# A change to a kernel

A Trainium2 kernel in raw Bass. Each change is traced through the code before it is run; then its result is given, and at the end why.

## The inputs

From the reference program:

~~~python
D_MODEL = 1024
BATCH = 1
SEQ = 1024
DEPTH = 1
GLA_HEADS = 4
GLA_DK = 128
GLA_DV = 256
GLA_GATE_RANK = 16
GLA_TAU = 16.0
GLA_CHUNK = 64
MLA_HEADS = 8
MLA_Q_RANK = 384
MLA_KV_RANK = 256
MLA_NOPE = 128
MLA_ROPE = 64
MLA_V = 128
ROPE_THETA = 10000.0
ATTN_BLOCK = 128
D_FF = 2816
CONV_WIDTH = 3
DN_ALPHA = (2.0 * DEPTH) ** 0.25
DN_BETA = (8.0 * DEPTH) ** -0.25
LN_EPS = 1e-5
RMS_EPS = 1e-6
IN_SPLITS = (
    GLA_HEADS * GLA_DK,
    GLA_HEADS * GLA_DK,
    GLA_HEADS * GLA_DV,
    GLA_GATE_RANK,
    GLA_HEADS * GLA_DV,
    MLA_Q_RANK,
    MLA_KV_RANK,
    MLA_ROPE,
    D_MODEL,
    D_MODEL,
)
D_IN = sum(IN_SPLITS)
kernel_name = "hybrid_gla_mla_convffn_deepnorm"
_drawn_inputs = setup_inputs
def setup_inputs(seed: int = 0) -> dict:
    key = jax.random.key(seed)
    ks = jax.random.split(key, 24)
    f32 = jnp.float32
    L = DEPTH
    def w(k, shape, fan_in, scale=1.0):
        return jax.random.normal(k, shape, f32) * (scale * fan_in ** -0.5)
    def gain(k, shape):
        return 1.0 + 0.02 * jax.random.normal(k, shape, f32)
    def bias(k, shape):
        return 0.02 * jax.random.normal(k, shape, f32)
    x = jax.random.normal(ks[0], (BATCH, SEQ, D_MODEL), f32)
    offs = jax.random.randint(ks[1], (BATCH, 1), 0, 4096, dtype=jnp.int32)
    positions = (offs + jnp.arange(SEQ, dtype=jnp.int32)[None, :]).astype(jnp.int32)
    return {
        "x": x,
        "positions": positions,
        "w_in": w(ks[2], (L, D_MODEL, D_IN), D_MODEL),
        "gla_w_gate_up": w(ks[3], (L, GLA_GATE_RANK, GLA_HEADS * GLA_DK), GLA_GATE_RANK),
        "gla_b_gate": bias(ks[4], (L, GLA_HEADS * GLA_DK)),
        "gla_norm_g": gain(ks[5], (L, GLA_DV)),
        "w_gla_o": w(ks[6], (L, GLA_HEADS * GLA_DV, D_MODEL), GLA_HEADS * GLA_DV),
        "mla_q_norm_g": gain(ks[7], (L, MLA_Q_RANK)),
        "mla_w_uq": w(ks[8], (L, MLA_Q_RANK, MLA_HEADS * (MLA_NOPE + MLA_ROPE)), MLA_Q_RANK),
        "mla_kv_norm_g": gain(ks[9], (L, MLA_KV_RANK)),
        "mla_w_ukv": w(ks[10], (L, MLA_KV_RANK, MLA_HEADS * (MLA_NOPE + MLA_V)), MLA_KV_RANK),
        "w_mla_o": w(ks[11], (L, MLA_HEADS * MLA_V, D_MODEL), MLA_HEADS * MLA_V),
        "w_out": w(ks[12], (L, D_MODEL, D_MODEL), D_MODEL, DN_BETA),
        "ln1_g": gain(ks[13], (L, D_MODEL)),
        "ln1_b": bias(ks[14], (L, D_MODEL)),
        "w_up": w(ks[15], (L, D_MODEL, 2 * D_FF), D_MODEL),
        "conv_w": w(ks[16], (L, CONV_WIDTH, 2 * D_FF), CONV_WIDTH),
        "conv_b": bias(ks[17], (L, 2 * D_FF)),
        "w_down": w(ks[18], (L, D_FF, D_MODEL), D_FF, DN_BETA),
        "ln2_g": gain(ks[19], (L, D_MODEL)),
        "ln2_b": bias(ks[20], (L, D_MODEL)),
    }
def setup_inputs(seed=0):
    import zlib
    import numpy as np
    out = dict(_drawn_inputs(seed))
    spreads = {}
    factors = {'gla_w_gate_up': 3.326,
     'gla_b_gate': 21.68,
     'gla_norm_g': 43.037,
     'mla_q_norm_g': 8.0,
     'mla_kv_norm_g': 8.0,
     'ln1_b': 2.749,
     'conv_b': 6.995,
     'ln2_g': 8.036,
     'ln2_b': 8.359}
    for name, (base, spread) in spreads.items():
        noise = np.random.default_rng([zlib.crc32(name.encode()), seed]).standard_normal(out[name].shape)
        drawn = base * np.exp(spread * noise) if base else spread * noise
        out[name] = __import__('jax').numpy.asarray(drawn.astype(out[name].dtype))
    for name, factor in factors.items():
        out[name] = (out[name] * factor).astype(out[name].dtype)
    return out
~~~

## The kernel

This version passes the check below. Parts that the changes do not touch are left out, as marked.

~~~python
from contextlib import ExitStack
import concourse.bass as bass
from concourse import mybir
F32 = mybir.dt.float32
F32R = mybir.dt.float32r
I32 = mybir.dt.int32
ALU = mybir.AluOpType
ACT = mybir.ActivationFunctionType
AX = mybir.AxisListType.X
P = 128
HALF = 512
D, S = 1024, 1024
KT, TT = D // P, S // P
GH, DK, DV, RANK, TAU, CHUNK = 4, 128, 256, 16, 16.0, 64
# ... lines 15 to 17 left out
FT = DFF // P
# ... lines 19 to 34 left out
CHUNKS = S // CHUNK
PI = 3.141592653589793
class Chain:
# ... lines 38 to 43 left out
    def wait(self, value=None):
        self.eng.wait_ge(self.sem, self.n if value is None else value)
def block_kernel(nc, x, positions, w_in, gla_w_gate_up, gla_b_gate, gla_norm_g, w_gla_o, mla_q_norm_g,
# ... lines 47 to 49 left out
    with ctx:
# ... lines 51 to 55 left out
        psum = [psum_all[:, i * HALF:(i + 1) * HALF] for i in range(8)]
        class Region:
            def __init__(self, start, size):
                self.at, self.end = start, start + size
            def __call__(self, name, shape, dt=F32):
# ... lines 61 to 63 left out
                t = nc.alloc_sbuf_tensor_at(name, list(shape), dt, offset=self.at)
                self.at += -(-size // 32) * 32
                assert self.at <= self.end, (name, self.at, self.end)
# ... lines 67 to 75 left out
        w_raw = [wreg(f"w_raw{i}", [P, 2048]) for i in range(2)]
# ... lines 77 to 79 left out
        ident = creg("ident", [P, P])
# ... lines 81 to 87 left out
        QK = KT // 2
        areg = Region(A0, 64 * KB)
        xT_hi = areg("xT_hi", [P, KT, S], F32R)
        xT_lo = areg("xT_lo", [P, KT, S], F32R)
        xT_raw = nc.alloc_sbuf_tensor_at("xT_raw", [P, KT, S], F32, offset=A0 + 32 * KB)
# ... lines 93 to 99 stand in the diff
        xs1 = [put(f"xs1_{u}", (P, HALF), 64 + 2 * u) for u in range(2)]
        xs2 = [put(f"xs2_{u}", (P, HALF), 68 + 2 * u) for u in range(2)]
        xp1 = [put(f"xp1_{u}", (P, HALF), 72 + 2 * u) for u in range(2)]
        xp5 = [put(f"xp5_{u}", (P, HALF), 76 + 2 * u) for u in range(2)]
# ... lines 104 to 242 left out
        AR, AL = 5, 6
# ... lines 244 to 259 left out
        win = w_in[0].rearrange("(k p) c -> p k c", p=P)
# ... lines 261 to 264 left out
        def raw(n, k, c):
# ... lines 266 to 271 left out
        for h in range(GH):
            slot(("qk", h), KT, 2 * DK, (0, DK, win[:, :, C_Q + h * DK:C_Q + (h + 1) * DK]),
                 (DK, DK, win[:, :, C_K + h * DK:C_K + (h + 1) * DK]))
            slot(("v", h), KT, DV, (0, DV, win[:, :, C_V + h * DV:C_V + (h + 1) * DV]))
# ... lines 276 to 284 left out
        for j in range(4):
            slot(("mlao", j), KT, 256, (0, 256, w_mla_o[0].rearrange("(k p) c -> p k c", p=P)[:, :, j * 256:(j + 1) * 256]))
        wout = w_out[0].rearrange("(k p) c -> p k c", p=P)
        WOUT = [(th, dh, part) for th in range(2) for dh in range(2) for part in ((1, 0) if th and dh else (0, 1))]
        for j, (th, dh, part) in enumerate(WOUT):
            slot(("wout", j), 4, HALF, (0, HALF, wout[:, 4 * part:4 * part + 4, dh * HALF:(dh + 1) * HALF]))
# ... lines 291 to 293 left out
        NEAR, FAR = slice(0, HALF), slice(HALF, D)
        DN = ("A11", "S1", "A12", "S2", "S4", "S3", "A22")
# ... lines 296 to 301 left out
        def w_part(n, k_no, c0, c, lo=False):
            width = slots[n][2]
            t = (w_lo if lo else w_hi)[wbuf(n)]
            return t[:, k_no * width + c0:k_no * width + c0 + c]
        XPAIRS = 7
# ... lines 307 to 313 stand in the diff
            return (w_lo if lo else w_hi)[b][:, g % 4 * HALF:(g % 4 + 1) * HALF]
        def x_operand(g):
            u = g % 2
            return {"A11": w_raw[u][:, 0:HALF], "A12": w_raw[u][:, HALF:2 * HALF],
                    "A22": w_raw[u][:, 3 * HALF:4 * HALF], "S1": xs1[u][:, :], "S3": xs1[u][:, :],
                    "S2": xs2[u][:, :], "S4": w_raw[u][:, HALF:2 * HALF]}[order(g // 14)[g % 14 // 2]]
        def x_moving(what, j):
            near, far = slice(0, HALF), slice(HALF, S)
            if what in ("A11", "A12", "S4"):
                k, c = {"A11": (j, near), "A12": (QK + j, near), "S4": (QK + j, far)}[what]
                return xT_hi[:, k, c], xT_lo[:, k, c]
            hi, lo = {"S1": (x1_hi, x1_lo), "S2": (x2_hi, x2_lo), "S3": (x3_hi, x3_lo), "A22": (x4_hi, x4_lo)}[what]
            return hi[:, j, :], lo[:, j, :]
        def x_raw(k):
            return (xr11 if k < QK else xr21)[:, k % QK, :]
        PAIRS = FT // 2
        PRODUCTS = 14 * PAIRS
        FIRST = ("A11", "A12", "S1", "S4", "S3", "S2", "A22")
        OTHER = ("A11", "A12", "S1", "S4", "S2", "S3", "A22")
# ... lines 333 to 336 left out
        def ring(g, lo=False):
            b = wbuf(slot_no[("wout", 6)])
            t = (w_lo if lo else w_hi)[b if g % 8 < 4 else 1 - b]
            return t[:, g % 4 * HALF:(g % 4 + 1) * HALF]
        def operand(g):
# ... lines 342 to 344 left out
            return {"A11": w_raw[u][:, 0:HALF], "A12": w_raw[u][:, HALF:2 * HALF],
# ... lines 346 to 350 left out
        def up_bank(u, c):
            return psum[4 * u + c]
# ... lines 353 to 357 left out
        tile_in = [sem(f"tile_in{t}") for t in range(TT)]
        par_landed = sem("par_landed")
        xt_done = sem("xt_done")
# ... lines 361 to 375 left out
        for half in range(2):
            group(("gate", 0, half), "a")
        for half in range(2):
# ... lines 379 to 431 left out
        sm = {n: sem(n) for n in names}
        sig_st = [sem("sig_st0"), sem("sig_st1")]
        ld_in = [sem("ld_in0"), sem("ld_in1")]
        ga_in = [sem("ga_in0"), sem("ga_in1")]
# ... lines 436 to 448 left out
        upg_in, upv_in = [sem("upg_in0"), sem("upg_in1")], [sem("upv_in0"), sem("upv_in1")]
# ... lines 450 to 506 left out
        def xd(what, j):
            return sm["t_dve"], X_DVE.index((what, j)) + 1
        def xa(what, j):
            return sm["t_act"], X_ACT.index((what, j)) + 1
# ... lines 511 to 580 left out
        WD_IN = ((v_out[0], 192), (v_out[1], 160), (v_out[2], 160), (tile_in[7], 80))
        WD_NAMES = ("wd11", "wd12", "wd21", "wd22")
        def wd_in(what, m):
            n = NK * WD_NAMES.index(what) + m
            landed, first = WD_IN[n % 4]
# ... lines 586 to 594 left out
        def _(sp):
# ... lines 596 to 600 left out
            def slot_load(n):
                name, k, c, parts = slots[n]
                if name[0] == "mla":
                    at = 0
                    for what, src in parts:
                        kk = QKT if what == "q" else KVT
                        dst = w_raw[wbuf(n)][:, at * P:(at + kk) * P].rearrange("p (k c) -> p k c", k=kk)
                        sp.dma_start(dst, src).then_inc(w_landed[wbuf(n)], 16)
                        at += kk
                else:
                    for c0, cc, src in parts:
                        sp.dma_start(raw(n, k, c)[:, :, c0:c0 + cc], src).then_inc(w_landed[wbuf(n)], 16)
            def x_load(m, u, second):
                at = w_raw[u][:, second * 2 * HALF:(second + 1) * 2 * HALF].rearrange("p (k c) -> p k c", k=KT)
                c0 = XTILES[2 * (2 * m + u) + second]
                sp.dma_start(at, win[:, :, c0:c0 + P]).then_inc((upv_in if second else upg_in)[u], 16)
            def parameters(part):
                if part == 0:
# ... lines 619 to 624 left out
                with nc.allow_non_contiguous_dma("a few hundred parameters, once"):
                    if part == 1:
                        sp.dma_start(pos_i[:, :], positions[0].rearrange("(t p) -> p t", p=P)).then_inc(par_landed, 16)
                        sp.dma_start(b_gate[:, :], gla_b_gate[0].rearrange("(j p) -> p j", p=P)).then_inc(par_landed, 16)
                        sp.dma_start(norm_g[:, :], gla_norm_g[0].rearrange("(j p) -> p j", p=P)).then_inc(par_landed, 16)
                    if part == 2:
                        sp.dma_start(lat_g[:, 0:QKT], mla_q_norm_g[0].rearrange("(j p) -> p j", p=P)).then_inc(par_landed, 16)
# ... lines 632 to 645 stand in the diff
                if m + 1 < XPAIRS:
                    for u in range(2):
                        sp.wait_ge(*xs_made(m, "S3", u))
                        sp.wait_ge(sm["up_w"], x_place(m, "S4", u) + 1)
                        x_load(m + 1, u, 0)
                    for u in range(2):
                        sp.wait_ge(sm["up_w"], x_place(m, "A22", u) + 1)
                        x_load(m + 1, u, 1)
                if m < 3:
                    parameters(m)
            sp.wait_ge(sm["up_mm"], XPRODUCTS - 8)
            slot_load(0)
            sp.wait_ge(sm["up_w"], XPRODUCTS)
# ... lines 659 to 696 left out
            def up_load(m, u, value):
                i = 2 * m + u
                at = w_raw[u][:, value * 2 * HALF:(value + 1) * 2 * HALF].rearrange("p (k c) -> p k c", k=KT)
                c0 = value * DFF + i * P
                sp.dma_start(at, wup[:, :, c0:c0 + P]).then_inc((upv_in if value else upg_in)[u], 16)
            def f_store(m):
                last = m == PAIRS - 1
                for what, src, landed, made in (("A11", up_g[0][0], f_out[0], 3 if last else 1), ("A22", up_g[1][1], f_rest, 2 if last else 4),
                                                ("A12", up_g[1][0], f_out[1], 4)):
                    sp.wait_ge(sm["f_ok"], 4 * m + made)
                    sp.dma_start(d_f[DN.index(what), m], src[:, :]).then_inc(landed, 16)
                sp.wait_ge(sm["f_sums"], m + 1)
                for what, src, landed in (("S1", f_sum[0], s_out), ("S3", up_g[0][1], f_rest), ("S2", f_sum[1], s_out), ("S4", f_sum[2], s_out)):
                    sp.dma_start(d_f[DN.index(what), m], src[:, :]).then_inc(landed, 16)
            def fa_load(g):
# ... lines 712 to 715 left out
                sp.dma_start(dn_src(g), d_f[p, m]).then_inc(tile_in[dn_load(g) % AR], 16)
            def wd_load(what, m):
                n = NK * WD_NAMES.index(what) + m
                landed, value = wd_in(what, m)
                if n >= 4:
                    sp.wait_ge(landed, value - 16)
                dst = {"wd11": wd11, "wd12": wd12, "wd21": wd21, "wd22": wd22}[what][m]
                q, c = {"wd11": (0, NEAR), "wd12": (0, FAR), "wd21": (1, NEAR), "wd22": (1, FAR)}[what]
                sp.dma_start(dst[:, :], wdq[q][:, m, c]).then_inc(landed, 16)
# ... lines 725 to 757 left out
            for m in range(PAIRS):
                if m + 1 < PAIRS:
                    for u in range(2):
                        sp.wait_ge(*s_made(m, "S3", u))
                        sp.wait_ge(sm["up_w"], XPRODUCTS + place(m, "S4", u) + 1)
# ... lines 763 to 767 left out
                if m + 1 < PAIRS:
                    for u in range(2):
                        sp.wait_ge(sm["up_w"], XPRODUCTS + 14 * m + 13 + u)
# ... lines 771 to 774 left out
            sp.wait_ge(sm["up_mm"], XPRODUCTS + place(PAIRS - 1, "A12", 1) + 1)
# ... lines 776 to 782 left out
            sp.wait_ge(sm["up_mm"], XPRODUCTS + place(PAIRS - 1, "S1", 1) + 1)
# ... lines 784 to 786 left out
            sp.wait_ge(sm["up_mm"], XPRODUCTS + place(PAIRS - 1, "S2", 1) + 1)
# ... lines 788 to 790 left out
            sp.wait_ge(sm["up_mm"], XPRODUCTS + place(PAIRS - 1, "S3", 1) + 1)
# ... lines 792 to 795 left out
            sp.wait_ge(sm["up_mm"], DN0)
# ... lines 797 to 819 left out
            sp.dma_start(out[0, 7 * P:8 * P, HALF:D], z[7][:, HALF:D]).then_inc(sm["out_stored"], 16)
        @block.gpsimd
        def _(pool):
# ... lines 823 to 846 left out
            def x_low(g):
                pool.wait_ge(sm["up_hi"], g + 1)
                nc.gpsimd.tensor_tensor(x_ring(g, True), x_operand(g), x_ring(g).bitcast(F32), ALU.subtract).then_inc(sm["up_w"], 1)
# ... lines 850 to 854 left out
            def x_s24(m, u):
# ... lines 856 to 858 left out
                pool.wait_ge(sm["up_w"], x_place(m, "A12", u) + 1)
                x_sum(w_raw[u][:, HALF:2 * HALF], w_raw[u][:, HALF:2 * HALF], xs2[u][:, :], ALU.subtract)
            def x_s3(m, u):
                pool.wait_ge(sm["up_w"], x_place(m, "S1", u) + 1)
# ... lines 863 to 875 left out
            for m in range(1, XPAIRS):
# ... lines 877 to 888 left out
                if m == 2:
                    for j in range(QK):
                        pool.wait_ge(*xa("b12_hi", j))
                        nc.gpsimd.tensor_tensor(xT_lo[:, j, HALF:], xT_raw[:, j, HALF:], xT_hi[:, j, HALF:].bitcast(F32), ALU.subtract).then_inc(sm["t_pool"], 1)
            def split_part(n, part, parts):
# ... lines 894 to 898 left out
                if part == 0:
                    pool.wait_ge(w_landed[b], landed_value[n])
                    if n >= down0 and n < down0 + 2:
                        pool.wait_ge(sm["up_mm"], XPRODUCTS + (PRODUCTS - 4 if n == down0 else PRODUCTS))
                    elif n >= 2:
                        pool.wait_ge(*used_at(n - 2))
                    else:
                        pool.wait_ge(sm["up_mm"], XPRODUCTS if n else XPRODUCTS - 10)
# ... lines 907 to 961 left out
            for n in range(mla0 + MH + 1, down0):
# ... lines 963 to 965 left out
                for part in range(parts):
                    split_part(n, part, parts)
            def up_low(g):
                pool.wait_ge(sm["up_hi"], XPRODUCTS + g + 1)
                nc.gpsimd.tensor_tensor(ring(g, True), operand(g), ring(g).bitcast(F32), ALU.subtract).then_inc(sm["up_w"], 1)
            def w_sum(dst, a, b, op):
                nc.gpsimd.tensor_tensor(dst[:, :], a, b, op).then_inc(sm["s_ok"], 1)
            def s1_sum(m, u):
                pool.wait_ge(upv_in[u], 16 * (XPAIRS + m + 1))
                w_sum(s1_sb[u], w_raw[u][:, 2 * HALF:3 * HALF], w_raw[u][:, 3 * HALF:4 * HALF], ALU.add)
            def s24_sums(m, u):
                pool.wait_ge(*s_made(m, "S1", u))
                w_sum(s2_sb[u], s1_sb[u][:, :], w_raw[u][:, 0:HALF], ALU.subtract)
                pool.wait_ge(*s_made(m, "S2", u))
                pool.wait_ge(sm["up_w"], XPRODUCTS + place(m, "A12", u) + 1)
                w_sum(s4_sb[u], w_raw[u][:, HALF:2 * HALF], s2_sb[u][:, :], ALU.subtract)
            def s3_sum(m, u):
# ... lines 983 to 989 stand in the diff
            for u in range(2):
                s24_sums(0, u)
            for u in range(2):
                up_low(place(0, "S1", u))
# ... lines 994 to 1014 left out
        def _(pe):
            def free(kind):
                p = earlier[gid[kind]]
                if p is not None:
                    pe.wait_ge(*ev_at[p])
            def split3(out_ap, terms, start=True, stop=True, more=False):
                for i, (ah, al, bh, bl) in enumerate(terms):
                    pe.matmul(out_ap, ah, bh, start=start and i == 0, stop=False, skip_group_check=more)
                    pe.matmul(out_ap, ah, bl, start=False, stop=False, skip_group_check=more)
                    last = pe.matmul(out_ap, al, bh, start=False, stop=stop and i == len(terms) - 1, skip_group_check=more)
# ... lines 1025 to 1029 left out
            def feature_group(kind, name, c0, c, half):
# ... lines 1031 to 1033 left out
                split3(bank(kind)[0:c, :], [(w_part(n, k, c0, c), w_part(n, k, c0, c, True), xT_hi[:, k, hs], xT_lo[:, k, hs])
                                            for k in range(KT)]).then_inc(mm, 1)
            def qk_group(h, j):
                feature_group(("qk", h, j), ("qk", h), j // 2 * P, P, j % 2)
            def v_group(h, j):
# ... lines 1039 to 1041 left out
                for i in range(2):
                    t = 2 * j + i
                    last = split3(bank(kind)[:, i * DV:(i + 1) * DV],
                                  [(xT_hi[:, k, t * P:(t + 1) * P], xT_lo[:, k, t * P:(t + 1) * P],
                                    w_part(n, k, 0, DV), w_part(n, k, 0, DV, True)) for k in range(KT)])
                last.then_inc(mm, 1)
            def transposes(kind, srcs):
                free(kind)
                for i, s_ap in enumerate(srcs):
                    last = pe.transpose(bank(kind)[:, i * P:(i + 1) * P], s_ap, ident[:, :])
                last.then_inc(mm, 1)
# ... lines 1053 to 1058 left out
            def att_part(h, t):
# ... lines 1060 to 1063 left out
                c = slice(t * P, (t + 1) * P)
# ... lines 1065 to 1067 left out
                pe.transpose(psum[7][:, 0:P], k[:, t, 1:3, :], ident[:, :]).then_inc(sm["att_mm"], 1)
# ... lines 1069 to 1077 left out
                if t > 0:
                    pe.matmul(psum[5][:, 0:DV], q_all[h % 2][:, t, 0:2, :], state[:, :], start=False, stop=True)
                pe.wait_ge(sm["kst_ok"], i + 1)
                pe.matmul(psum[6][:, 0:DV], kst[i % 2][:, :], v_tok[:, t, :], start=True, stop=True).then_inc(sm["ou_mm"], 1)
# ... lines 1082 to 1091 stand in the diff
                last.then_inc(xt_done, 1)
            UP_BANK = {"A11": 0, "A12": 0, "S1": 1, "S4": 1, "S2": 3, "S3": 2, "A22": 2}
            def x_product(m, what, u, js=range(QK)):
                g = x_place(m, what, u)
                wh, wl = x_ring(g), x_ring(g, True)
                pe.wait_ge(sm["up_w"], g + 1)
                last = split3(up_bank(u, UP_BANK[what]),
                              [(wh[:, j * P:(j + 1) * P], wl[:, j * P:(j + 1) * P], *x_moving(what, j)) for j in js],
# ... lines 1100 to 1125 stand in the diff
            x_product(0, "A12", 1)
            for m in range(XPAIRS):
                for what in order(m):
                    for u in range(2):
                        if m == 0 and what in ("A11", "A12"):
                            continue
                        if what == "A11":
                            pe.wait_ge(*x_out(m - 1, "C11", u))
                        if what == "A12":
                            pe.wait_ge(sm["snap"], 4 * m + u + 1)
                        if what == "S1":
                            pe.wait_ge(*(x_out(m - 1, "C12", u) if m else xd("t1_lo", QK - 1)))
                        if what == "S4":
                            pe.wait_ge(sm["snap"], 4 * m + u + 3)
                            if m == 0:
                                pe.wait_ge(*xd("b22_lo", QK - 1))
                        if what == "S3":
                            pe.wait_ge(*(x_out(m - 1, "C21", u) if m else xd("t2_lo", u)))
                        if what == "S2":
                            pe.wait_ge(*(x_out(m - 1, "C22", u) if m else xd("t2_lo", QK - 1)))
                        if what == "A22":
                            if m == 0:
                                pe.wait_ge(*xd("t4_lo", QK - 1))
                            pe.wait_ge(*xu_made(m, "c22", u))
                        x_product(m, what, u)
            last_m = XPAIRS - 1
# ... lines 1152 to 1159 left out
            for k in range(4):
                last = pe.transpose(psum[7][:, k * 2 * FT:(k + 1) * 2 * FT], cw_rows[:, k, :], ident[0:2 * FT, 0:2 * FT])
            last.then_inc(sm["par_mm"], 1)
# ... lines 1163 to 1165 left out
            for half in range(2):
                kind = ("krT", half)
                free(kind)
                for i in range(4):
                    t = 4 * half + i
                    last = pe.transpose(bank(kind)[:, i * 96:(i + 1) * 96], rk_kr[:, t * P:(t + 1) * P], ident[0:96, 0:96])
                last.then_inc(mm, 1)
# ... lines 1173 to 1219 left out
            def o3_transposes(half):
                pe.wait_ge(sm["o_scaled"], GH + half)
                for vt in range(2):
                    if half:
                        pe.wait_ge(sm["o3_ev"], vt + 1)
                    for i in range(4):
                        last = pe.transpose(psum[6 + vt][:, i * P:(i + 1) * P], o_tok[1][:, 4 * half + i, vt * P:(vt + 1) * P], ident[:, :])
                    last.then_inc(sm["o3_mm"], 1)
# ... lines 1228 to 1292 left out
            def scores(s):
# ... lines 1294 to 1305 left out
                for c0 in range(0, w, HALF):
# ... lines 1307 to 1312 left out
                    last = pe.matmul(o, qrA[h % 2][:, q], kB[:, c], start=False, stop=True)
                last.then_inc(sm["s_mm"], 1)
            def probs_t(s):
                h, qb = block_at(s)
                pe.wait_ge(sm["p_norm"], s + 1)
                for g in range(1 if qb < 4 else 2):
# ... lines 1319 to 1321 left out
                    for kb in range(4 * g, min(qb + 1, 4 * g + 4)):
                        last = pe.transpose(psum[4 + tg % 2][:, (kb - 4 * g) * P:(kb - 4 * g + 1) * P],
                                            p_sb[s % 3][:, kb * P:(kb + 1) * P], ident[:, :])
                    last.then_inc(sm["t_mm"], 1)
            def values(s):
# ... lines 1327 to 1335 left out
                for kb in range(4 * sb + 4):
# ... lines 1337 to 1339 left out
                    last = pe.matmul(psum[6][:, c], vl[:, kb, :], pT_hi[:, kb, c], start=False, stop=kb == 4 * sb + 3)
# ... lines 1341 to 1370 left out
            for i, g in enumerate(MO_ORDER):
# ... lines 1372 to 1376 left out
                ks = [KT - 1] if g < 3 else [0, 1, 2, 3, 4, 6, 5, 7]
                split3(mo_bank(i), mo_terms(g, ks), start=g >= 3, more=g < 3).then_inc(sm["mo_mm"], 1)
            def rows_t(half, k, bk):
                for j in range(4):
                    last = pe.transpose(psum[bk][:, j * P:(j + 1) * P], h_tok[:, 4 * half + j, k * P:(k + 1) * P], ident[:, :])
                last.then_inc(sm["hT_mm"], 1)
            for j, (th, dh, part) in enumerate(WOUT):
# ... lines 1384 to 1391 left out
                for t in range(4 * th, 4 * th + 4):
# ... lines 1393 to 1396 left out
                    last = split3(psum[4 * (1 - dh) + t % 4],
# ... lines 1398 to 1413 left out
            def product(m, what, u, js=range(QK)):
                g = place(m, what, u)
                bh, bl = moving(what)
                wh, wl = ring(g), ring(g, True)
                pe.wait_ge(sm["up_w"], XPRODUCTS + g + 1)
                last = split3(up_bank(u, UP_BANK[what]),
# ... lines 1420 to 1472 left out
            def down(g, t):
# ... lines 1474 to 1482 left out
                hi, lo = fa[g % AL]
                c = slice(t * P, (t + 1) * P)
                last = split3(psum[bk], [(hi[:, c], lo[:, c], ring(PRODUCTS + g), ring(PRODUCTS + g, True))],
# ... lines 1486 to 1509 left out
        def _(ve):
# ... lines 1511 to 1627 left out
            def gate_scan(h, first):
                b, cs = gb_b[h % 2], range(CHUNKS // 2) if first else range(CHUNKS // 2, CHUNKS)
# ... lines 1630 to 1676 left out
            def o_norm(h):
# ... lines 1678 to 1683 left out
                for part in range(parts):
                    ts = slice(part * n, (part + 1) * n)
                    o = o_tok[h % 2][:, ts, :]
                    V.tensor_tensor(o, o, rs[h % 2][:, ts].unsqueeze(2).broadcast_to((P, n, DV)), ALU.mult).then_inc(sm["o_scaled"], 1)
# ... lines 1688 to 1721 left out
            ve.wait_ge(sm["up_mm"], XPRODUCTS)
# ... lines 1723 to 1782 left out
            for j in range(4):
                half, vt = divmod(j, 2)
                hs = slice(half * HALF, (half + 1) * HALF)
# ... lines 1786 to 1796 left out
                                       ALU.mult, ALU.subtract).then_inc(sm["c_low"], 1)
            for i in range(16):
                f, half = divmod(i, 2)
                ve.wait_ge(mm, gid[("go", i)] + 1)
                if i >= 2:
                    ve.wait_ge(m_out[i % 2], 16 * (i // 2))
                op(V.tensor_tensor(bank(("go", i)), bank(("go", i)), part_sb[8 * half + f][:, :], ALU.add))
                ve.wait_ge(ga_in[i % 2], 16 * (i // 2 + 1))
                V.tensor_tensor(m_st[i % 2][:, :], bank(("go", i)), ga_st[i % 2][:, :], ALU.mult).then_inc(ev_v, 1)
                if i in (7, 9, 11, 13):
                    c_low((i - 7) // 2)
                if i == 14:
                    c_low(4)
            def pj_low(h, j):
                u = 4 * (h - 1) + j
                ve.wait_ge(sm["pj_hi"], u + 1)
                dst, hs = (qT, kT)[j // 2][h % 2], slice(j % 2 * HALF, (j % 2 + 1) * HALF)
# ... lines 1814 to 1889 left out
            ve.wait_ge(sm["vd2"], KT + 1)
# ... lines 1891 to 1923 left out
            def rows_low(k):
                lo, hi = (b11_lo, b11_hi) if k < QK else (b21_lo, b21_hi)
                ve.wait_ge(*act_made("h_hi" if k < QK else "r21", k))
                split_lo(lo[:, k % QK, :], psum[k % QK], hi[:, k % QK, :]).then_inc(sm["t_dve"], 1)
# ... lines 1928 to 2015 left out
            def taps(dst, out_ap, b0, half, fcol):
                c0 = b0 * HALF + half * HALF
                lo = 1 if half == 0 else 0
                op(V.scalar_tensor_tensor(dst[:, lo:HALF], psum_all[:, c0 + lo - 1:c0 + HALF - 1], cw[:, 1, fcol:fcol + 1],
                                          dst[:, lo:HALF], ALU.mult, ALU.add))
                lo = 2 if half == 0 else 0
# ... lines 2022 to 2062 left out
            def add_u2(m, u):
                ve.wait_ge(sm["up_mm"], XPRODUCTS + place(m, "S2", u) + 1)
                ve.wait_ge(sm["snap"], 4 * XPAIRS + 4 * m + u + 3)
                V.tensor_tensor(u2_sb[u][:, :], up_bank(u, 3), p1_sb[u][:, :], ALU.add).then_inc(sm["u_sum"], 1)
                ve.wait_ge(*u_made(m, "u2", u))
                V.tensor_tensor(up_bank(u, 1), up_bank(u, 1), u2_sb[u][:, :], ALU.add).then_inc(sm["u_sum"], 1)
            def add_u3(m, u):
                ve.wait_ge(sm["up_mm"], XPRODUCTS + place(m, "S3", u) + 1)
                op(V.tensor_tensor(up_bank(u, 2), up_bank(u, 2), u2_sb[u][:, :], ALU.add))
                V.tensor_tensor(up_bank(u, 3), up_bank(u, 2), p5_sb[u][:, :], ALU.add).then_inc(sm["u_sum"], 1)
# ... lines 2073 to 2075 left out
            def wd_low(g):
                ve.wait_ge(sm["up_hi"], DN0 + g + 1)
# ... lines 2078 to 2162 left out
            def evict(what, t):
                p = DN.index(what)
                n = 4 * p + t + 1
                if what == "S3":
                    ve.wait_ge(sm["snap"], S3_SNAP + t + 1)
# ... lines 2168 to 2170 left out
                rows = {"A11": ((t, FAR), (4 + t, NEAR), (4 + t, FAR)), "S1": ((t, FAR), (4 + t, FAR)), "A12": ((t, NEAR),),
# ... lines 2172 to 2174 left out
                else:
                    ve.wait_ge(sm["up_mm"], DN0 + (p + 1) * NK)
# ... lines 2177 to 2237 left out
        def _(ac):
# ... lines 2239 to 2241 left out
                sc.done(ins)
                sc.wait()
            def x_high(g):
                m, k, u = g // 14, g % 14 // 2, g % 2
# ... lines 2246 to 2252 stand in the diff
                    ac.wait_ge(*xs_made(m, order(m)[k], u))
                A.copy(x_ring(g), x_operand(g)).then_inc(sm["up_hi"], 1)
            def x_near(k):
                ac.wait_ge(xt_done, k + 1)
                A.copy(xT_hi[:, k, 0:HALF], psum[X_BANK[k]]).then_inc(sm["t_act"], 1)
            def x_copy(k):
                ac.wait_ge(*xd("lo", k))
                A.copy(x_raw(k), psum[X_BANK[k]]).then_inc(sm["t_act"], 1)
            def x_r12(j):
                ac.wait_ge(xt_done, KT + 1 + X_ORDER.index(j))
                A.copy(xT_raw[:, j, HALF:], psum[T1_BANK[j]]).then_inc(sm["t_act"], 1)
            def x_b22(j):
                ac.wait_ge(xt_done, KT + 1 + X_ORDER.index(QK + j))
                A.copy(xT_hi[:, QK + j, HALF:], psum[T2_BANK[j]]).then_inc(sm["t_act"], 1)
            def x_t1(j):
                ac.wait_ge(*xd("t1", j))
                A.copy(x1_hi[:, j, :], psum[T1_BANK[j]]).then_inc(sm["t_act"], 1)
            def x_t3(j):
                ac.wait_ge(*xd("t3", j))
                A.copy(x3_hi[:, j, :], psum[T2_BANK[j]]).then_inc(sm["t_act"], 1)
            def x_t2(j):
                ac.wait_ge(*xd("t4", j))
                A.copy(x2_hi[:, j, :], psum[T2_BANK[j]]).then_inc(sm["t_act"], 1)
            def x_t4(j):
                ac.wait_ge(*xd("t4", j))
                A.copy(x4_hi[:, j, :], xr4[:, j, :]).then_inc(sm["t_act"], 1)
            def x_b12(j):
                ac.wait_ge(*xd("t3", j))
                A.copy(xT_hi[:, j, HALF:], xT_raw[:, j, HALF:]).then_inc(sm["t_act"], 1)
            def x_snap1(m, u):
                if m:
                    ac.wait_ge(*xu_made(m - 1, "c22", u))
                ac.wait_ge(sm["up_mm"], 14 * m + u + 1)
                A.copy(xp1[u][:, :], up_bank(u, 0)).then_inc(sm["snap"], 1)
            def x_snap5(m, u):
                if m:
                    ac.wait_ge(*xu_made(m - 1, "c22", u))
                ac.wait_ge(sm["up_mm"], 14 * m + 5 + u)
                A.copy(xp5[u][:, :], up_bank(u, 1)).then_inc(sm["snap"], 1)
            def x_evict(m, what, u):
                if what == "C11":
                    ac.wait_ge(sm["up_mm"], x_place(m, "A12", u) + 1)
                elif what == "C21":
                    ac.wait_ge(sm["up_mm"], x_place(m, "A22", u) + 1)
# ... lines 2297 to 2301 left out
                src = up_bank(u, {"C11": 0, "C12": 1, "C21": 2, "C22": 3}[what])
                tile = 2 * (2 * m + u) + (what in ("C21", "C22"))
                if tile < 24:
                    A.activation(x_st[n % 2][:, :], src, ACT.Sigmoid if tile < 16 else ACT.Silu).then_inc(sm["x_ev"], 1)
                else:
                    A.copy(x_st[n % 2][:, :], src).then_inc(sm["x_ev"], 1)
                ac.wait_ge(sm["x_ev"], n + 1)
# ... lines 2309 to 2320 stand in the diff
            x_copy(4)
            x_copy(5)
            x_high(3)
            x_snap1(0, 0)
            x_snap1(0, 1)
# ... lines 2326 to 2331 left out
            x_high(4)
            x_high(5)
# ... lines 2334 to 2339 left out
            for g in range(6, 10):
                x_high(g)
# ... lines 2342 to 2347 left out
            x_high(10)
            x_high(11)
            x_t2(0)
            x_t2(1)
            x_high(12)
# ... lines 2353 to 2434 left out
            for i in range(2):
                ac.wait_ge(sig_st[i], 16 * 4 * XPAIRS)
# ... lines 2437 to 2541 left out
            def ga_load(g):
                f, half = divmod(g, 2)
                ac.dma_start(ga_st[g % 2][:, :], d_sga[f * P:(f + 1) * P, half * HALF:(half + 1) * HALF]).then_inc(ga_in[g % 2], 16)
# ... lines 2545 to 2678 left out
            def row_norms(rows, rst, t, names, first=0, last=TT):
                v, s_, r_, n_ = (sm[x] for x in names)
                if t < last:
                    ac.wait_ge(v, t + 1)
                    A.activation(rst[:, t, 0:1], rst[:, t, 0:1], ACT.Sqrt).then_inc(s_, 1)
                if t > first:
                    ac.wait_ge(r_, t)
                    A.activation(rows[:, t - 1, :], rows[:, t - 1, :], ACT.Identity, bias=rst[:, t - 1, 2:3], scale=rst[:, t - 1, 1:2]).then_inc(n_, 1)
            def up_high(g):
                m, k, u = g // 14, g % 14 // 2, g % 2
                if g < 4:
                    ac.wait_ge(w_used, 4)
                elif g < 8:
                    ac.wait_ge(sm["wo_mm"], 16)
# ... lines 2693 to 2699 stand in the diff
                    ac.wait_ge(*s_made(m, order(m)[k], u))
                A.copy(ring(g), operand(g)).then_inc(sm["up_hi"], 1)
            for t in range(5):
                row_norms(h_tok, lrs, t, ("ln_v", "ln_s", "ln_r", "ln_n"), 0, 4)
# ... lines 2704 to 2725 left out
            def snap1(m, u):
                if m:
                    ac.wait_ge(*u_made(m - 1, "c22", u))
                ac.wait_ge(sm["up_mm"], XPRODUCTS + 14 * m + u + 1)
                A.copy(p1_sb[u][:, :], up_bank(u, 0)).then_inc(sm["snap"], 1)
            def snap5(m, u):
                if m:
                    ac.wait_ge(*u_made(m - 1, "c22", u))
                ac.wait_ge(sm["up_mm"], XPRODUCTS + 14 * m + 5 + u)
                A.copy(p5_sb[u][:, :], up_bank(u, 1)).then_inc(sm["snap"], 1)
            def gate_id(m, u, half):
                if half:
                    ac.wait_ge(*u_made(m, "c12", u))
                else:
                    ac.wait_ge(sm["up_mm"], XPRODUCTS + 14 * m + 3 + u)
# ... lines 2741 to 2744 left out
                A.activation(up_g[u][half][:, :], up_bank(u, half), ACT.Identity, bias=cw[:, 3, fc:fc + 1], scale=cw[:, 2, fc:fc + 1]).then_inc(sm["g_id"], 1)
# ... lines 2746 to 2748 left out
            def end_value_id(u, half):
# ... lines 2750 to 2754 left out
                else:
                    ac.wait_ge(sm["up_mm"], XPRODUCTS + 14 * m + 13 + u)
                A.activation((up_v if half else u2_sb)[u][:, :], up_bank(u, 2 + half), ACT.Identity, bias=cw[:, 3, fc:fc + 1],
                             scale=cw[:, 2, fc:fc + 1]).then_inc(sm["v_id"], 1)
            def value_id(m, u, half):
                i = 4 * m + 2 * u + half
                ac.wait_ge(sm["up_mm"], XPRODUCTS + 14 * m + 13 + u)
# ... lines 2762 to 2764 left out
                A.activation(up_v[half][:, :], up_bank(u, 2 + half), ACT.Identity, bias=cw[:, 3, fc:fc + 1], scale=cw[:, 2, fc:fc + 1]).then_inc(sm["v_id"], 1)
            def r12_part(j):
                ac.wait_ge(sm["hT_mm"], KT + 1 + T_ORDER.index(j))
                A.activation(r12[:, j, :], psum[T1_BANK[j]], ACT.Identity, bias=ln_cols[:, 1, j:j + 1],
                             scale=ln_cols[:, 0, j:j + 1]).then_inc(sm["t_act"], 1)
            def b22_part(j):
                k = QK + j
                bk = psum[T2_BANK[j]]
                ac.wait_ge(sm["hT_mm"], KT + 1 + T_ORDER.index(k))
# ... lines 2774 to 2831 left out
            def fa_high(g):
                ac.wait_ge(sm["up_mm"], DN0 + (g - AL + 1 if g >= AL else -6))
                if g == NK - 1:
                    ac.wait_ge(sm["f_ok"], 4 * PAIRS - 1)
                else:
                    ac.wait_ge(tile_in[dn_load(g) % AR], 16 * (dn_load(g) // AR + 2))
                A.copy(fa[g % AL][0][:, :], dn_src(g)).then_inc(sm["fs_hi"], 1)
            def wd_high(g):
                p, m = divmod(g, NK)
                ac.wait_ge(sm["up_mm"], DN0 + g - 7)
                ac.wait_ge(*(wd_in("wd11", m), dn_sum("t1", m), wd_in("wd21", m), dn_sum("t2", m), dn_sum("t2", m), dn_sum("t3", m), dn_sum("t4", m))[p])
                A.copy(ring(PRODUCTS + g), dn_w(g)).then_inc(sm["up_hi"], 1)
# ... lines 2844 to 2936 left out
~~~

## The check

Each version is built for the chip and then run in the instruction-level simulator with its race detector on. The run must end, and the outputs must be finite and agree with the reference within bounds. A version can fail by a data race, a semaphore race, a deadlock, NaN or inf, wrong values, a read of memory that it has not written, or a refusal by the build. The simulator fills memory that was never written with NaN and refuses most reads of bytes that still belong to an earlier tile. The race detector takes semaphore waits and drains, with what follows from them, as order. Queue order serves between TensorE's matmuls and transposes, except in the row-tile case below; on another engine it does not order a compute instruction's write after an earlier compute instruction's read, whatever the distance. It also counts as data races, when nothing orders them, two engines on one PSUM bank and 32-partition quadrant, reads included; two matmuls from different row tiles of one tiling mode into one bank and quadrant; and two Pool instructions in which different Q7 cores both read or both write the same 16 partitions, the cores being counted from each operand's start partition. A wait on an engine's compute instruction covers its earlier compute instructions. Most reads of SBUF or PSUM bytes last written under another tensor's name are refused, padding included.

## Change 1, to the kernel above

~~~diff
--- before.py
+++ after.py
@@ -93,7 +93,8 @@
         def put(name, shape, kb, dt=F32, home=R0):
             return nc.alloc_sbuf_tensor_at(name, list(shape), dt, offset=home + kb * KB)
         blk = (P, QK, HALF)
-        x_tok = [put(f"x_tok{t}", (P, D), 32 + 4 * t) for t in range(TT)]
+        x_all = put("x_all", (P, TT, D), 32)
+        x_tok = [x_all[:, t, :] for t in range(TT)]
         x1_hi, x1_lo, x2_hi, x2_lo, x3_hi, x3_lo, x4_hi, x4_lo = [
             put(f"x{1 + i // 2}_{'hl'[i % 2]}", blk, 8 * i, F32R) for i in range(8)]
         xr11, xr21, xr4 = put("xr11", blk, 16), put("xr21", blk, 24), put("xr4", blk, 56)
@@ -307,7 +308,7 @@
         XPRODUCTS = 14 * XPAIRS
         XTILES = [C_GA + i * P for i in range(8)] + [C_GB + i * P for i in range(8)]
         XTILES += [C_OG + i * P for i in range(8)] + [C_CQ + i * P for i in range(4)]
-        X_BANK = (0, 4, 1, 5, 2, 6, 3, 7)
+        X_BANK = (1, 5, 2, 6, 3, 7, 1, 5)
         X_ORDER = (0, 1, 4, 5, 6, 7, 2, 3)
         def x_ring(g, lo=False):
             b = 1 if g % 8 < 4 or g >= XPRODUCTS - 8 else 0
@@ -632,14 +633,24 @@
                         sp.dma_start(ln_cols[:, 0, :], ln1_g[0].rearrange("(j p) -> p j", p=P)).then_inc(par_landed, 16)
                         sp.dma_start(ln_cols[:, 1, :], ln1_b[0].rearrange("(j p) -> p j", p=P)).then_inc(par_landed, 16)
                         sp.dma_start(lat_g[:, QKT:], mla_kv_norm_g[0].rearrange("(j p) -> p j", p=P)).then_inc(par_landed, 16)
-            def x_rows(t):
-                sp.dma_start(x_tok[t][:, :], x[0, t * P:(t + 1) * P, :]).then_inc(tile_in[t], 16)
+            def x_block(ts, half, landed):
+                cs = slice(0, D) if half is None else slice(half * HALF, (half + 1) * HALF)
+                rows = x[0, ts.start * P:ts.stop * P, cs].rearrange("(t p) c -> p t c", p=P)
+                sp.dma_start(x_all[:, ts, cs], rows).then_inc(landed, 16)
+            def x_load_first(u, part):
+                ks = slice(part * QK, (part + 1) * QK)
+                at = w_raw[u][:, part * HALF:(part + 1) * HALF].rearrange("p (k c) -> p k c", k=QK)
+                sp.dma_start(at, win[:, ks, XTILES[2 * u]:XTILES[2 * u] + P]).then_inc(upg_in[u], 16)
             for t in range(4):
-                x_rows(t)
+                x_block(slice(t, t + 1), 0, tile_in[t])
             for u in range(2):
-                x_load(0, u, 0)
-            for t in range(4, TT):
-                x_rows(t)
+                x_load_first(u, 0)
+            for i in range(2):
+                x_block(slice(2 * i, 2 * i + 2), 1, tile_in[4 + i])
+            for u in range(2):
+                x_load_first(u, 1)
+            for i in range(2):
+                x_block(slice(4 + 2 * i, 6 + 2 * i), None, tile_in[6 + i])
             for u in range(2):
                 x_load(0, u, 1)
             for m in range(XPAIRS):
@@ -983,7 +994,7 @@
                 pool.wait_ge(sm["up_w"], XPRODUCTS + place(m, "S1", u) + 1)
                 w_sum(s1_sb[u], w_raw[u][:, 0:HALF], w_raw[u][:, 2 * HALF:3 * HALF], ALU.subtract)
             for u in range(2):
-                pool.wait_ge(upg_in[u], 16 * (XPAIRS + 1))
+                pool.wait_ge(upg_in[u], 16 * (XPAIRS + 2))
                 s1_sum(0, u)
             for g in range(4):
                 up_low(g)
@@ -1082,10 +1093,14 @@
             pe.wait_ge(consts, 5)
             for t in range(4):
                 pe.wait_ge(tile_in[t], 16)
-                for k in range(KT):
+                for k in range(QK):
                     last = pe.transpose(psum[X_BANK[k]][:, t * P:(t + 1) * P], x_tok[t][:, k * P:(k + 1) * P], ident[:, :])
                     if t == 3:
                         last.then_inc(xt_done, 1)
+            def x_near_t(k):
+                for t in range(4):
+                    last = pe.transpose(psum[X_BANK[k]][:, t * P:(t + 1) * P], x_tok[t][:, k * P:(k + 1) * P], ident[:, :])
+                last.then_inc(xt_done, 1)
             def x_rows_t(k, bk):
                 for j in range(4):
                     last = pe.transpose(psum[bk][:, j * P:(j + 1) * P], x_tok[4 + j][:, k * P:(k + 1) * P], ident[:, :])
@@ -1100,26 +1115,45 @@
                               start=what in ("A11", "S1", "S2", "S3") and js[0] == 0, stop=js[-1] == QK - 1, more=what in ("A12", "S4", "A22"))
                 if js[-1] == QK - 1:
                     last.then_inc(sm["up_mm"], 1)
-            pe.wait_ge(*xd("lo", 3))
-            for u in range(2):
-                pe.wait_ge(*xa("raw", u))
-                x_product(0, "A11", u)
-            pe.wait_ge(*xd("raw", 3))
-            for t in range(4, TT):
-                pe.wait_ge(tile_in[t], 16)
+            def x_first(u):
+                wh, wl = x_ring(u), x_ring(u, True)
+                pe.wait_ge(sm["up_hi"], u + 1)
+                for j in range(QK):
+                    near_hi, near_lo = x_moving("A11", j)
+                    js = slice(j * P, (j + 1) * P)
+                    pe.wait_ge(*xa("hi", j))
+                    pe.matmul(up_bank(u, 0), wh[:, js], near_hi, start=j == 0, stop=False)
+                    pe.wait_ge(*xd("lo", j))
+                    pe.matmul(up_bank(u, 0), wh[:, js], near_lo, start=False, stop=False)
+                pe.wait_ge(sm["up_w"], u + 1)
+                for j in range(QK):
+                    last = pe.matmul(up_bank(u, 0), wl[:, j * P:(j + 1) * P], x_moving("A11", j)[0], start=False, stop=j == QK - 1)
+                last.then_inc(sm["up_mm"], 1)
+            x_first(0)
+            for i in range(2):
+                pe.wait_ge(tile_in[4 + i], 16)
+            x_near_t(4)
+            x_near_t(5)
+            for i in range(2):
+                pe.wait_ge(*xa("raw", i))
+                x_near_t(6 + i)
+            x_first(1)
+            pe.wait_ge(sm["snap"], 1)
+            pe.wait_ge(*xd("lo", 7))
+            x_product(0, "A12", 0, (0, 1))
+            for i in range(2):
+                pe.wait_ge(tile_in[6 + i], 16)
+            pe.wait_ge(*xa("raw", 5))
+            pe.wait_ge(*xd("raw", 7))
             x_rows_t(0, 1)
             x_rows_t(1, 5)
-            pe.wait_ge(*xa("raw", 5))
-            pe.wait_ge(*xd("raw", 7))
+            x_product(0, "A12", 0, (2, 3))
             x_rows_t(4, 2)
             x_rows_t(5, 6)
             x_rows_t(6, 3)
             x_rows_t(7, 7)
-            pe.wait_ge(sm["snap"], 1)
-            x_product(0, "A12", 0, (0, 1))
             pe.wait_ge(*xd("t1_lo", 0))
             x_rows_t(2, 1)
-            x_product(0, "A12", 0, (2, 3))
             pe.wait_ge(*xd("t1_lo", 1))
             x_rows_t(3, 5)
             pe.wait_ge(sm["snap"], 2)
@@ -2246,7 +2280,7 @@
                 if g >= 8:
                     ac.wait_ge(sm["up_mm"], g - 7 if g < XPRODUCTS - 6 else g - 3)
                 if k in (0, 1):
-                    ac.wait_ge(upg_in[u], 16 * (m + 1))
+                    ac.wait_ge(upg_in[u], 16 * (m + 2 if m or k else 1))
                 elif k == 6:
                     ac.wait_ge(upv_in[u], 16 * (m + 1))
                 else:
@@ -2309,12 +2343,13 @@
                 dst = (d_sga, d_sgb, d_ogs, d_lat)[tile // 8]
                 half = what in ("C12", "C22")
                 ac.dma_start(dst[tile % 8 * P:(tile % 8 + 1) * P, half * HALF:(half + 1) * HALF], x_st[n % 2][:, :]).then_inc(sig_st[n % 2], 16)
-            for k in range(4):
+            x_near(0)
+            x_high(0)
+            for k in range(1, 4):
                 x_near(k)
-            x_high(0)
+            x_high(1)
             x_copy(0)
             x_copy(1)
-            x_high(1)
             for k in range(4, KT):
                 x_near(k)
             x_high(2)
@@ -2693,7 +2728,7 @@
                 else:
                     ac.wait_ge(sm["up_mm"], XPRODUCTS + g - 7)
                 if k in (0, 1):
-                    ac.wait_ge(upg_in[u], 16 * (XPAIRS + m + 1))
+                    ac.wait_ge(upg_in[u], 16 * (XPAIRS + m + 2))
                 elif k == 6:
                     ac.wait_ge(upv_in[u], 16 * (XPAIRS + m + 1))
                 else:
~~~

### Trace

1. The hunks in order.
 - `x_all` becomes one `(P, TT, D)` tensor at R0+32 KB, and `x_tok[t]` becomes a view of it.
 - `X_BANK` becomes (1,5,2,6,3,7,1,5).
 - SP replaces `x_rows` and the first `x_load(0, u, 0)` by `x_block` on `tile_in[0..7]` and by `x_load_first(u, part)`, two DMAs per `upg_in[u]`.
 - Pool's wait on `upg_in` rises to `16 * (XPAIRS + 2)`.
 - PE transposes k=0..3 first, then `x_near_t(4..7)`. `x_first` replaces `x_product(0, "A11", u)`, and the A12 pieces move.
 - ACT's `upg_in` thresholds change in `x_high` and `up_high`.
 - ACT's opening order becomes near 0, high 0, near 1..3, high 1, copies 0 and 1.

2. Space and names. `x_all` takes 8·1024·4 = 32768 bytes, from 32 to 64 KB, exactly the eight former 4 KB tiles. `xr4` at 56 KB and the x3/x4 halves still overlap it. Near transposes read tokens 0..3 (32 to 48 KB). `x_t3` writes x3_hi only behind `xd("t3", j)`, which follows row transposes issued later on PE than every `x_near_t`. Those reads are therefore earlier and covered by the PE waits. Tokens 4..7 are read by `x_rows_t` in an unchanged sequence. The DVE lines that write x3_lo and xr4 are left out.

3. Is every byte of x loaded before it is read? `x_block(slice(t,t+1), 0, tile_in[t])` brings columns 0..511 of tokens 0..3, which serve k=0..3 after `tile_in[t] >= 16`. Blocks 0:2 and 2:4 with half 1 land on `tile_in[4]` and `tile_in[5]`, both waited for before `x_near_t(4)`. Blocks 4:6 and 6:8, full width, land on `tile_in[6]` and `tile_in[7]`, both waited for before `x_rows_t(0, 1)`. Each semaphore gets exactly 16, as before, so `16 * (dn_load(g) // AR + 2)` and the 80 in `WD_IN` keep their base. The DMA views have matching shapes [128,2,512] and [128,2,1024].

4. Do the PSUM banks collide? The first products use banks 0 and 4, which `X_BANK` no longer names. k=4 and k=5 take fresh banks 3 and 7. k=6 reuses bank 1, last read by near 0, lo 0 and raw 0. `pe.wait_ge(*xa("raw", 0))` covers raw 0, which itself waited for `xd("lo", 0)`, and near 0 is earlier on ACT. k=7 on bank 5 is closed likewise by raw 1. Row transposes then write 1,5,2,6,3,7. `xa("raw", 5)` covers banks 3 and 7, and `xd("raw", 7)` covers the DVE readers. Both now precede `x_rows_t(0, 1)`, as reuse of banks 1 and 5 by k=6 and 7 requires.

5. Do the waits form a cycle? ACT near 0 needs `xt_done` 1, high 0 needs the first weights, and near 1..3 need 2..4. All four increments come before `x_first`. High 1 needs only SP's load. Copies 0 and 1 need lo 0 and lo 1. `x_first(0)` needs hi/lo 0..3 and Pool's low 0. Then `x_near_t(4..7)` gives `xt_done` 5..8, which releases near 4..7. `x_first(1)` raises `up_mm` to 2. ACT's `x_snap1(0, 0)` needs `up_mm` 1 and gives `snap` 1, which PE awaits after `x_first(1)`. No cycle appears in the printed lines.

6. The order of `t_act` increments remains near 0..3, raw 0, raw 1, near 4..7, since `x_high` increments `up_hi`. `X_ACT` thus stays valid. `xt_done` counts 9 onward still follow `X_ORDER` 0,1,4,5,6,7,2,3.

7. Arithmetic of `x_first`: for each j it issues wh·hi (start at j=0) and wh·lo, then wl·hi for all j, with stop at j=3. These are the same twelve products in another order. Bank 0 receives no other start meanwhile, so its `has_written` bits survive. A12 continues with start false; pieces (0,1) need hi/lo 4 and 5, and `xd("lo", 7)` precedes them. This closes.

8. Totals on `upg_in[u]`. The first trip adds 32, and the x_loads for m=1..6 add 96, giving 128 = 16·8. The first `up_load` makes 144 = 16·(7+2), which matches Pool's wait and `16 * (XPAIRS + m + 2)` at m=0. For x at m=1, 48 = 16·3, and at m=6, 128. At m=0, k=1 the wait is 32, both halves. The totals agree.

9. What remains is the wait at m=0, k=0: `ac.wait_ge(upg_in[u], 16 * (m + 2 if m or k else 1))`, that is 16. Which increments can meet it? SP issues `x_load_first(0, 0)` and `x_load_first(1, 0)`, then two `x_block` DMAs, then `x_load_first(0, 1)` and `x_load_first(1, 1)`. The printed SP code has no wait anywhere between them. Both parts use `.then_inc(upg_in[u], 16)`, so part 1 can be in flight while part 0 has not landed. Does queue order close this? The Trainium skill's page "DMA: Bandwidth & Descriptors" says completion is not FIFO per issuing engine. It also says that two in-flight DMAs sharing one semaphore can satisfy a lower threshold with the later one's increments.

10. Could another wait order part 1 after ACT's wait? ACT reaches `x_high(0)` only after `xt_done` 1, but nothing feeds back to SP. By then part 1 may already be issued, so the 16 is open to increments of both DMAs. `x_high(0)` could then read `w_raw[0][:, 0:HALF]` before part 0 has fully landed; `x_high(1)` has the same hole. By contrast `x_load(m + 1, u, 0)` waits for `up_w` of S4, which follows ACT's wait through `up_hi`, and `wd_load` waits for `value - 16` before adding to a shared semaphore. The old code had a single 16-count DMA here, so the hazard is new.

11. Are there other partial waits? At m=0, k=1 the 32 is the full sum of everything then issued, and the m=1 load comes only after Pool's `up_w` for S4. That wait is sound. Any Pool wait on `upg_in` in the omitted lines near `x_s24` cannot be judged here.

12. Weighing. Banks, counts, data coverage and queue order hold. The one fault is the wait for 16 on `upg_in[0]` and `upg_in[1]` while two unordered 16-count DMAs target each. It is present by structure on every schedule, and it is met at the first `x_high`. The resulting unordered read of `w_raw` is its consequence, so a data race report is the second possibility. The forecast is a semaphore race.

Verdict before the run: it fails with a semaphore race (chance of passing: 13 in 100).

### Result

The version failed with a semaphore race.

~~~text
SemaphoreRace: Activation (I-16261) waits for semaphore $249 upg_in0 >= 16, which can be met by SP (I-347) (incremented it to 16) and also by SP (I-351) (incremented it to 32): on hardware the wait may pass after either.
~~~

## Trying a fix

Step 9 found it: Activation (I-16261) is `x_high(0)` waiting for 16 on `upg_in0`; the two SP increments, to 16 and 32, are `x_load_first(0, 0)` and `x_load_first(0, 1)`. The repair must order part 1 after part 0's landing; `upg_in[1]` needs the same, so the helper is patched.

~~~diff
--- before.py
+++ after.py
@@ -640,4 +640,6 @@
             def x_load_first(u, part):
                 ks = slice(part * QK, (part + 1) * QK)
+                if part:
+                    sp.wait_ge(upg_in[u], 16)
                 at = w_raw[u][:, part * HALF:(part + 1) * HALF].rearrange("p (k c) -> p k c", k=QK)
                 sp.dma_start(at, win[:, ks, XTILES[2 * u]:XTILES[2 * u] + P]).then_inc(upg_in[u], 16)
~~~

SP issues part 1 only once part 0's 16 have arrived, so no increment of part 1 can help meet the wait for 16 in `x_high(0)` or `x_high(1)`. All totals stay, 32 per first trip. The new wait depends only on an earlier DMA, so it cannot close a cycle. The risk is a second fault that the first report hid, likely in the DVE or Pool lines left out; the printed bank and order waits hold. Chance of passing: 85 in 100.

The patched version passed the check.

The pass confirms that holding part 1 until part 0's 16 has arrived removes the reported race, and no second fault appeared; the patched version was not run on a chip. This cures the fault. It gives up the overlap of the two parts for each `u`, and SP's later `x_block` and `x_load` calls queue behind the waits. The try's "must" is too strong: part 1 ordered after ACT's wait would also serve, and a semaphore of its own for part 0 would remove the shared count and keep that overlap. The wait on `upg_in[1]` was not tested alone.

## Why change 1 failed

A later increment on a shared semaphore is safe for a lower threshold if it is ordered after that wait, or after the increments that the wait counted. The split gave neither. The page that step 9 names is why issue order does not serve. Before the change one `x_load(0, u, 0)` gave the first 16, and the next load on `upg_in[u]` waited for `up_w` of S4.

A chip could be harmed: `x_high(0)` might copy columns of `w_raw[0]` that had not landed. That was not run.

The trace in hindsight. The forecast was right. Steps 9 and 10 decided it, and both hold: no wait stands between the two parts on SP, and nothing feeds ACT's progress back. Recounted, step 8's totals of 128 and 144 and step 7's twelve products hold, and the patched version keeps them. The failing result names only `upg_in0`; the same hole for `upg_in1`, which step 10 found, follows from the same lines. Step 2 left the DVE writes of x3_lo and xr4 open, and step 11 the omitted Pool waits; the patched version keeps those lines and met no complaint. The data race that step 12 held second was not reported.

To carry over. Where a semaphore can receive increments that a wait for a count does not count, as when one load is split into two DMAs and a consumer waits for the first part only, check that each such increment is ordered after that wait or after the increments that the wait counts; otherwise it can help to meet the count too early.
